# A change to a kernel

A Trainium2 kernel in raw Bass. Each change is traced through the code before it is run; then its result is given, and at the end why.

## The inputs

From the reference program:

~~~python
D_MODEL = 1024
BATCH = 1
SEQ = 256
DEPTH = 2
HEAD_DIM = 64
ATTN_Q_HEADS = 8
ATTN_KV_HEADS = 2
ATTN_GROUP = ATTN_Q_HEADS // ATTN_KV_HEADS
ATTN_WIDTH = ATTN_Q_HEADS * HEAD_DIM
ATTN_KV_WIDTH = ATTN_KV_HEADS * HEAD_DIM
WINDOW = 128
ATTN_BLOCK = 128
RWKV_HEADS = 8
RWKV_WIDTH = RWKV_HEADS * HEAD_DIM
DECAY_LORA = 64
ICLR_LORA = 64
GATE_LORA = 128
RWKV_SIZES = (RWKV_WIDTH, RWKV_WIDTH, RWKV_WIDTH, DECAY_LORA, ICLR_LORA, GATE_LORA)
RWKV_COLS = sum(RWKV_SIZES)
RWKV_LN_EPS = 64e-5
RET_HEADS = 8
RET_WIDTH = RET_HEADS * HEAD_DIM
RET_CHUNK = 128
ROPE_BASE = 10000.0
N_BRANCH = 3
IN_SIZES = (ATTN_WIDTH, ATTN_KV_WIDTH, ATTN_KV_WIDTH, RWKV_COLS,
            RET_WIDTH, RET_WIDTH, RET_WIDTH, RET_WIDTH, N_BRANCH * D_MODEL)
IN_WIDTH = sum(IN_SIZES)
D_FF = -((-8 * D_MODEL) // (3 * 256)) * 256
NORM_EPS = 1e-6
DEPTH_2 = 1
MIX_WIDTH = D_MODEL
MLSTM_WIDTH = MIX_WIDTH // 2
MLSTM_HEADS = 4
MLSTM_HEAD_DIM = MLSTM_WIDTH // MLSTM_HEADS
MLSTM_CHUNK = 128
def setup_inputs(seed=0):
    out = dict(first_inputs(seed))
    for name, value in second_inputs(seed + 1).items():
        if name != "x":
            out[name + "_2"] = value
    return out
def setup_inputs(seed=0):
    import zlib
    import numpy as np
    out = dict(_drawn_inputs(seed))
    spreads = {}
    factors = {'attn_q_norm_g': 8.0,
     'attn_k_norm_g': 8.0,
     'attn_sinks': 29.424,
     'rwkv_w2': 8.0,
     'rwkv_k_k': 7.343,
     'rwkv_k_a': 4.51,
     'rwkv_lnx_g': 4.644,
     'rwkv_lnx_b': 4.991,
     'b_ada_2': 2.696,
     'g_mix_2': 5.49,
     'conv_qk_b_2': 34.292,
     'mlstm_norm_g_2': 8.0,
     'conv_hy_b_2': 3.012,
     'hy_freq_2': 5.851,
     'hyena_norm_g_2': 8.0,
     'g_ffn_2': 5.645,
     'g_final_2': 8.007}
    for name, (base, spread) in spreads.items():
        noise = np.random.default_rng([zlib.crc32(name.encode()), seed]).standard_normal(out[name].shape)
        drawn = base * np.exp(spread * noise) if base else spread * noise
        out[name] = jnp.asarray(drawn.astype(out[name].dtype))
    for name, factor in factors.items():
        out[name] = (out[name] * factor).astype(out[name].dtype)
    return out
~~~

## The kernel

This version passes the check below. Parts that the changes do not touch are left out, as marked.

~~~python
import math
from contextlib import ExitStack
import numpy as np
import concourse.bass as bass
import concourse.mybir as mybir
from concourse.alu_op_type import AluOpType as ALU
F32 = mybir.dt.float32
U32 = mybir.dt.uint32
F32R = mybir.dt.float32r
ACT = mybir.ActivationFunctionType
AX = mybir.AxisListType.X
P = 128
T = 256
# ... lines 14 to 17 left out
HD = 64
HEADS = 8
HB = HEADS * HD // P
# ... lines 21 to 29 left out
B_AK, B_AV, B_R, B_K, B_V, B_LORA, B_GD, B_AQ, B_RQ, B_RK, B_RV, B_RG, B_GATE = (
# ... lines 31 to 43 left out
Q_ADA = [30, 35, 36, 37, 38, 39]
# ... lines 45 to 54 left out
for _s, _q in list(zip(S_ADA, Q_ADA)) + [(_s, _q[-1]) for _s, _q in zip(S_MIX, Q_MIX)]:
# ... lines 56 to 64 left out
SIDES = (slice(0, HD), slice(HD, P))
# ... lines 66 to 68 left out
def taken_at(l, q):
    per_layer = sum(b == BY_ACT[q] for b in BY_ACT)
    return per_layer * l + sum(b == BY_ACT[q] for b in BY_ACT[:q + 1])
# ... lines 72 to 79 left out
def part_count(l, n, half=1):
    before = sum(2 if m in TILED else 1 for m in SPLIT if m < n)
    again = half if (l, n) == (0, 1) else l > 0 or n > 1
    return FIRST_PARTS - 1 + PARTS * l + before + (half + 1 if n in TILED else 1) + again
def low_count(l, n, half=1):
    return part_count(l, n, half) + (half if (l, n) == (0, 2) else l > 0 or n > 2)
C_ID, C_ONES, C_BD, C_PERM, C_DUP, C_COS, C_SIN = 0, 128, 256, 384, 512, 768, 1024
# ... lines 87 to 92 left out
C_N = C_HALF + 2
# ... lines 94 to 98 left out
P2_GMIX, P2_GFFN, P2_GFIN, P2_BIN, P2_BG, P2_CQW, P2_CQB, P2_CHW, P2_CHB, P2_MN, P2_HBIAS, P2_HN, P2_HY = (
    0, 8, 16, 24, 52, 56, 80, 88, 124, 136, 140, 148, 152)
P2_N = 155
# ... lines 102 to 107 stand in the diff
    c = np.zeros((P, C_N), np.float32)
    p, f = np.arange(P)[:, None], np.arange(P)[None, :]
    c[:, C_ID:C_ID + P] = p == f
# ... lines 111 to 124 stand in the diff
        c[:, at:at + P] = (p // (2 * m) == f // (2 * m)) & (p // m % 2 == 0) & (f // m % 2 == 1)
    for n, keep in enumerate([p > f, p <= f, p < f, p <= f]):
        c[:, C_GRAM + n * P:C_GRAM + (n + 1) * P] = keep
    c[:, C_CAUSAL:C_CAUSAL + P] = np.where(f <= p, 0, NEG)
    c[:, C_BAND:C_BAND + P] = np.where(f > p, 0, NEG)
    c[:, C_BAND + P:C_BAND + 2 * P] = np.where(f <= p, 0, NEG)
    c[:, C_SEL:C_SEL + N_ADA] = p % 32 == np.arange(N_ADA)[None, :]
    c[:, C_HALF:C_HALF + 2] = p // (BLOCK // 2) % 2 == np.arange(2)[None, :]
    gamma = np.log1p(-np.power(2.0, -5.0 - np.arange(HEADS, dtype=np.float64)))[None, :, None]
    diff = np.arange(T)[None, None, :] - np.arange(P)[:, None, None]
    dec = np.where(diff >= 0, np.exp(gamma * np.maximum(diff, 0)), 0) * HD ** -0.5
    decay = np.concatenate([dec, dec[:, :, :P]], axis=2).astype(np.float32)
    return c, decay.reshape(P, HEADS * 3 * P)
def second_constants():
    c = np.zeros((P, D_N), np.float32)
    t, k = np.arange(T, dtype=np.float64), np.arange(T, dtype=np.float64) + 0.5
    ang = 2 * np.pi * t[:, None] * k[None, :] / (2 * T)
    fwd = np.stack([np.cos(ang), np.sin(ang)], axis=1)
    c[:, D_CS:D_CS + 1024] = fwd.reshape(TT, P, 512).transpose(1, 0, 2).reshape(P, 1024)
    inv = np.stack([np.cos(ang.T), np.sin(ang.T)], axis=1) / T
# ... lines 145 to 153 left out
    z = np.concatenate([tl, np.cos(bands * w), -np.sin(bands * w)], axis=-1)
# ... lines 155 to 169 left out
    return np.concatenate(parts, axis=1)
# ... lines 171 to 184 left out
    return np.concatenate(parts, axis=1)
def build(nc, io):
    ctx = ExitStack()
    with ctx:
# ... lines 189 to 200 left out
        con = sb("con", [P, C_N])
        proj = sb("proj", [P, 60, T])
# ... lines 203 to 206 left out
        work = sb("work", [P, 16640])
        small = sb("small", [P, 64])
        tri = sb("tri", [P, 2 * TT * HEADS * P])
# ... lines 210 to 214 left out
        PS = ctx.enter_context(nc.psum_tensor("PS", [P, 8, 512], F32))
# ... lines 216 to 230 left out
        def banks(at, n, *dims):
            v = PS[:, at:at + n, :].rearrange("p a b -> p (a b)")
            if dims:
                m = 1
                for d in dims:
                    m *= d
                v = v[:, 0:m]
            if len(dims) == 2:
                v = v.rearrange("p (a b) -> p a b", b=dims[1])
            if len(dims) == 3:
# ... lines 241 to 247 stand in the diff
        LM, Q1 = (tri[:, n * TT * HEADS * P:(n + 1) * TT * HEADS * P].rearrange("p (u s) -> p u s", s=P) for n in range(2))
        Q0 = w_(0, TT * HEADS, P)
        LP = proj[:, B_K:B_K + 4, :].rearrange("p a b -> p (a b)").rearrange("p (c i) -> p c i", i=BLOCK)
# ... lines 251 to 254 left out
        GM = w_(9216, HEADS, 3 * P)
        SHIFT = w_(0, RW_BLOCKS, T)
        VTOK, BKT = w_(13312, TT, 512), w_(14336, 2, 512)
        RHS, U, ST = w_(2048, HEADS, HD), w_(2560, HEADS, HD), w_(15872, HB, 2, HD)
        MID, SC, MIDE = small[:, 0:8].rearrange("p (a b) -> p a b", b=TT), small[:, 8:12], small[:, 12:16]
        MX, MM, SK, SUM, NEG_MAX = (small[:, c:c + 8] for c in range(16, 56, 8))
        ATS, SCO, PT = w_(0, 5, T), w_(9216, 1024), w_(10240, HEADS, P)
        KDUP, VATT = w_(1280, 2, T), w_(1792, TT, P)
        DEC, SM = tri[:, 0:HEADS * 3 * P].rearrange("p (h s) -> p h s", s=3 * P), w_(3072, HEADS, 3 * P)
        ROT = w_(12288, HB, T)
# ... lines 265 to 303 left out
        block_done = sem("block_done")
# ... lines 305 to 310 left out
        act_taken, dve_taken, silu_ready = sem("act_taken"), sem("dve_taken"), sem("silu_ready")
# ... lines 312 to 314 left out
        names = """z_ready lora_in lora_done lora_out kk_sq kk_ss kk_std kk_rs kk_wide cum_ready exps_ready gram_in bonus_in bonus_ss
            bonus_out tok_ready tok_out gm_zero pool_made gram_ready gram_taken l_ready l_taken lm_zero q1_zero q1_ready tq_ready q0_ready qt_ready w1_ready w1_masked dq_ready
            rhs_ready rhs_out u_ready u_out y_ready y_out s_ready st_ready ln_in ln_ss ln_std ln_rs ln_wide ob_ready
            att_sq att_ss att_std att_rs att_wide att_qk att_tr att_kv sc_ready sc_max sc_exp p_ready pt_ready pt_out oa_ready oa_out
            rot_ready rot_out vr_ready vr_out dec_loaded rs_ready rs_out oc_psum oc_out oc_sq oc_ss oc_std oc_rs oc_wide oc_ready""".split()
        L = {n: sem(n) for n in names}
        (z_ready, lora_in, lora_done, lora_out, kk_sq, kk_ss, kk_std, kk_rs, kk_wide, cum_ready, exps_ready, gram_in, bonus_in, bonus_ss,
         bonus_out, tok_ready, tok_out, gm_zero, pool_made, gram_ready, gram_taken, l_ready, l_taken, lm_zero, q1_zero, q1_ready, tq_ready, q0_ready, qt_ready, w1_ready, w1_masked, dq_ready,
         rhs_ready, rhs_out, u_ready, u_out, y_ready, y_out, s_ready, st_ready, ln_in, ln_ss, ln_std, ln_rs, ln_wide, ob_ready,
         att_sq, att_ss, att_std, att_rs, att_wide, att_qk, att_tr, att_kv, sc_ready, sc_max, sc_exp, p_ready, pt_ready, pt_out, oa_ready, oa_out,
         rot_ready, rot_out, vr_ready, vr_out, dec_loaded, rs_ready, rs_out, oc_psum, oc_out, oc_sq, oc_ss, oc_std, oc_rs, oc_wide, oc_ready) = (L[n] for n in names)
# ... lines 326 to 345 left out
        def hrow(h):
            return slice(HD * (h % 2), HD * (h % 2) + HD)
        def matrix(t, h):
            return HEADS * t + HEADS // 2 * (h % 2) + h // 2
# ... lines 350 to 417 left out
        extra_halves = (con[:, 256:256 + SLOT // 2], hT[:, :, :].rearrange("p k t -> p (k t)"))
# ... lines 419 to 439 left out
        S = {n: again[i - 1] if 0 < i <= len(again) else sem(n) for i, n in enumerate(names2)}
# ... lines 441 to 460 left out
        XH2 = rounded("xh2", "con", 256, [KD, T])
# ... lines 462 to 466 left out
        HIGH2 = {n: [rounded(f"high2_{n}_{i}", home, column, [2, 512])[:, :, :] for i, (home, column) in enumerate(at)]
# ... lines 468 to 470 left out
        def second_sync(sp, load, by_rows):
# ... lines 472 to 521 left out
            for half, dst in enumerate(extra_halves):
# ... lines 523 to 550 left out
        def second_tensor(pe):
# ... lines 552 to 561 left out
            def unread(bank, times=1):
                for _ in range(times):
                    nt.matmul(PS[:, bank, 0:T], ones, con[:, 0:T], start=True, stop=True)
# ... lines 565 to 666 left out
            def mlstm():
# ... lines 668 to 676 left out
                for n, src in enumerate((AA, EMR)):
# ... lines 678 to 864 left out
            def turned(e):
# ... lines 866 to 986 left out
        def second_scalar(act):
# ... lines 988 to 1025 left out
            def filter_spectra(lo, hi):
                for i in range(lo, hi):
                    o, s, kt = i // 4, i // 2 % 2, i % 2
                    act.wait_ge(kf_ready, i + 1)
                    na.activation(KF[:, kt, o, s, :], PS[:, 4 + i % 4, :], ACT.Copy).then_inc(kf_out, 1)
# ... lines 1031 to 1041 left out
            na.activation(XH2[:, :, :], hT[:, :, :], ACT.Copy).then_inc(xh2_ready, 1)
# ... lines 1043 to 1069 left out
            for t in range(TT):
                na.activation(VT2[:, t, :], PS[:, 4 + t, :], ACT.Copy).then_inc(m_out, 1)
# ... lines 1072 to 1076 left out
            na.activation(COLS, PS[:, 5, 0:32], ACT.Copy).then_inc(m_out, 1)
# ... lines 1078 to 1084 left out
            for o in range(2):
                for t in range(TT):
                    act.wait_ge(z_tr, 2 * o + t + 1)
                    na.activation(ZTOK[:, t, :], PS[:, 6 + t if o else (7, 0)[t], :], ACT.Copy).then_inc(z_out, 1)
# ... lines 1089 to 1108 left out
            na.activation(IG.rearrange("p a b -> p (a b)"), PS[:, 4, 0:32], ACT.Copy).then_inc(ix_out, 1)
            for n, row in enumerate((GATE_ROW, GAIN_ROW)):
                act.wait_ge(rows_made, n + 1)
                na.activation(row, banks(4, 2, 1024), ACT.Copy).then_inc(rows_taken, 1)
            with act.Fori(0, EXPERTS) as e:
# ... lines 1114 to 1116 left out
                na.activation(HTE, PS[:, 4, :], ACT.Copy).then_inc(ht_out, 1)
# ... lines 1118 to 1129 left out
        def second_vector(dve):
            nv = nc.vector
            count = [0]
            def link(ins):
                count[0] += 1
                ins.then_inc(vec2, 1)
                dve.wait_ge(vec2, count[0])
# ... lines 1137 to 1321 left out
            def route():
# ... lines 1323 to 1353 left out
                for a, src in enumerate((IDXF, VAL)):
# ... lines 1355 to 1366 left out
            def experts():
# ... lines 1368 to 1372 left out
                def staged(lo, hi, bank):
                    return nv.tensor_tensor(XS[:, lo:hi, :], banks(bank, 1, KD, PAIR * CAP)[:, lo:hi, :],
# ... lines 1375 to 1391 left out
                for n, (lo, hi) in enumerate(((0, FIRST_K), (FIRST_K, KD))):
# ... lines 1393 to 1451 left out
        def _(sp):
# ... lines 1453 to 1462 left out
            for l in range(LAYERS):
                for n in range(LAYER_SLOTS):
# ... lines 1465 to 1477 left out
                    elif n < N_PROJ // 2:
                        by_rows(io["w_in"][l][:, IN_ORDER[n]:IN_ORDER[n] + 512], s, 512)
                        if (l, n) == (0, 1):
                            sp.dma_start(con[:, C_BD:], io["constants"][:, C_BD:]).then_inc(con_loaded, 16)
# ... lines 1482 to 1495 left out
        def _(pool):
# ... lines 1497 to 1499 left out
            for l in range(LAYERS):
# ... lines 1501 to 1510 left out
                cos = con[:, C_COS:C_COS + T].unsqueeze(1).broadcast_to([P, HB, T])
                for n, at in enumerate((B_RQ, B_RK)):
                    x = proj[:, at:at + HB, :]
                    pool.wait_ge(rot_ready, n + 1)
                    pool.tensor_tensor(x, x, cos, ALU.mult).then_inc(pool_made, 1)
                pool.wait_ge(oc_out, 1)
                pool.tensor_tensor(GATED, proj[:, B_RQ:B_RQ + HB, :], proj[:, B_RG:B_RG + HB, :], ALU.mult).then_inc(pool_made, 1)
# ... lines 1518 to 1522 left out
        def _(pe):
# ... lines 1524 to 1528 left out
            def taken(l, q):
                if q >= 2:
                    pe.wait_ge(act_taken if BY_ACT[q - 2] else dve_taken, taken_at(l, q - 2))
                elif l:
                    pe.wait_ge(dve_taken, taken_at(l - 1, LAYER_BLOCKS + q - 2))
            def ada(l, n):
                q, s = Q_ADA[n], S_ADA[n] % RING
                pe.wait_ge(ring_full[s], full(l, S_ADA[n]))
                taken(l, q)
                for k in range(KD):
                    j = 32 * (k % 4)
                    mm = nt.matmul(PS[j:j + 32, bank(l, q), :], cond[:, k, 32 - n:64 - n], ring[:, s, 512 * k:512 * (k + 1)],
                                   start=(k < 4), stop=(k >= 4))
                mm.then_inc(block_done, 1)
            def ada_columns(l):
                taken(l, Q_COLS)
                pe.wait_ge(dve_taken, taken_at(l, Q_ADA[-1]))
                for b in range(4):
                    mm = nt.matmul(PS[:, bank(l, Q_COLS), N_ADA * b:N_ADA * (b + 1)], mod_rows[:, P * b:P * (b + 1)], con[:, C_SEL:C_SEL + N_ADA],
# ... lines 1548 to 1602 left out
            def split_product(l, q, n, weight, high_x, low_x, kn, n_blocks=2, low_at=None, last_at=None, total_of=None):
# ... lines 1604 to 1607 left out
                for b in range(n_blocks):
                    out = PS[:, bank(l, q), T * b:T * (b + 1)]
                    late = b == 0 and low_at is not None
                    for k in range(kn):
# ... lines 1612 to 1614 left out
                        if last_at is not None and k in (0, kn - 4):
                            pe.wait_ge(dve_taken, taken_at(l, q - 3 if k == 0 else q - 1))
# ... lines 1617 to 1693 left out
            def head_columns(bank, src, blocks, signal):
                half = head_step(blocks)
                for b in range(blocks):
                    for t in range(TT):
                        c = 2 * half * (TT * b + t)
                        mm = beside(PS[:, bank, c:c + 2 * half], src[:, b, P * t:P * (t + 1)], bd[:, HD - half:HD + half])
# ... lines 1700 to 1734 left out
            def rwkv_decayed():
                pe.wait_ge(gram_in, 1)
                for n, src in enumerate((AT, KK)):
# ... lines 1738 to 1742 left out
            def rwkv_triangles(t):
# ... lines 1744 to 1747 left out
                for h in range(HEADS):
# ... lines 1749 to 1752 left out
            def rwkv_blocks_transposed(t):
# ... lines 1754 to 1758 left out
                for i in range(HEADS):
                    mm = nt.transpose(PS[:, 6 + i // 4, P * (i % 4):P * (i % 4 + 1)], Q1[:, HEADS * t + i, :], ident)
                mm.then_inc(tq_ready, 1)
            def rwkv_grams(t):
                cols = slice(P * t, P * (t + 1))
# ... lines 1764 to 1777 stand in the diff
                              start=True, stop=True).then_inc(gram_ready, 1)
            def rwkv_levels(l):
                ada(l, 0)
                pe.wait_ge(q0_ready, GROUPS)
                pe.wait_ge(gram_taken, HEADS)
                for lev in range(BASE_LEVEL, LEVELS):
                    last = lev == LEVELS - 1
                    for pair in range(0, GROUPS, 2):
# ... lines 1786 to 1794 left out
                        for g in (pair, pair + 1):
# ... lines 1796 to 1799 left out
                            for i in range(4):
                                bk, c = 2 + 2 * (g % 2) + i // 2, 2 * P * (i % 2)
                                w, q = W1S[:, 4 * (g % 2) + i, :], Q1[:, 4 * g + i, :]
                                mm = beside(every_other(PS[:, bk, c:c + P], lev, 1), q, every_other(w, lev, 1))
# ... lines 1804 to 1818 stand in the diff
                    if t:
# ... lines 1820 to 1836 stand in the diff
                    nt.matmul(out, U[:, h, :], GM[:, h, 0:P], start=True, stop=False)
                    mm = nt.matmul(out, VTOK[:, t, HD * h:HD * (h + 1)], GM[:, h, 2 * P:3 * P], start=False, stop=(t == 0))
                    if t:
                        mm = nt.matmul(out, ST[:, h // 2, h % 2, :], AR[:, h // 2, t, 1, :], start=False, stop=True)
                mm.then_inc(y_ready, 1)
                if t == 0:
                    for h in range(HEADS):
                        out = PS[hrow(h), 2, HD * (h // 2):HD * (h // 2 + 1)]
# ... lines 1845 to 1851 stand in the diff
                pe.wait_ge(l_taken, GROUPS)
                head_columns(2, ATS, HB + 1, att_ss)
                pe.wait_ge(tok_out, 4)
# ... lines 1855 to 1862 left out
                for kv in range(2):
                    mm = nt.matmul(PS[:, 5, T * kv:T * (kv + 1)], con[:, C_DUP + P * kv:C_DUP + P * (kv + 1)], proj[:, B_AK, :],
# ... lines 1865 to 1868 left out
                for r, (t, heads) in enumerate(ROUNDS):
                    w = P * (t + 1)
                    for n, h in enumerate(heads):
# ... lines 1872 to 1884 left out
                    for n, h in enumerate(heads):
                        kv = h // 4
                        for j in range(t + 1):
                            mm = nt.matmul(PS[hrow(h), 4, P * (h // 2):P * (h // 2 + 1)], VATT[:, j, HD * kv:HD * (kv + 1)],
                                           PT[:, n * (t + 1) + j, :], start=(j == 0), stop=(j == t))
                    mm.then_inc(oa_ready, 1)
            def rwkv_norm_and_retention(l):
                def scores(lo, hi):
                    for i in range(lo, hi):
# ... lines 1894 to 1897 left out
                        nt.matmul(PS[:, bk, 0:T], proj[o, B_RK + b, 0:P], proj[o, B_RQ + b, :], start=True, stop=True)
                        nt.matmul(PS[:, bk, T:T + P], proj[o, B_RK + b, P:T], proj[o, B_RQ + b, P:T], start=True, stop=True)\
                            .then_inc(rs_ready, 1)
                pe.wait_ge(rot_out, 2)
                scores(0, 2)
# ... lines 1903 to 1909 stand in the diff
                mm.then_inc(vr_ready, 1)
# ... lines 1911 to 1917 stand in the diff
                head_rows(6, X2, HB, ln_wide)
                pe.wait_ge(rs_out, 5)
                for h in range(HEADS):
                    if h == 4:
                        pe.wait_ge(rs_out, HEADS)
                    o, b = hrow(h), h // 2
                    bk, c = 2 + b // 2, T * (b % 2)
                    nt.matmul(PS[o, bk, c:c + T], VRET[:, 0, HD * h:HD * (h + 1)], SM[:, h, 0:T], start=True, stop=False)
                    mm = nt.matmul(PS[o, bk, c + P:c + T], VRET[:, 1, HD * h:HD * (h + 1)], SM[:, h, T:T + P], start=False, stop=True)
# ... lines 1927 to 1934 left out
            def mix(l, br, lo, hi):
                src, at, ready = ((proj, B_AQ, oa_out), (Y, 0, ob_ready), (proj, B_RQ, oc_ready))[br]
# ... lines 1937 to 2024 left out
            pe.wait_ge(dve_taken, taken_at(LAYERS - 1, LAYER_BLOCKS - 1))
# ... lines 2026 to 2028 left out
        def _(act):
            na = nc.scalar
            def proj_out(l, lo, hi):
                for q in range(lo, hi):
                    act.wait_ge(block_done, done(l, q))
                    f = ACT.Copy
# ... lines 2035 to 2039 left out
            def high_weights(l, *slots):
                for n in slots:
# ... lines 2042 to 2047 left out
                    na.activation(high(n)[:, w], ring[:, n % RING, w], ACT.Copy).then_inc(high_ready, 1)
            def second_highs():
                act.wait_ge(ring_full[1], full(0, 1))
                for c in (0, 256):
                    na.activation(first_columns(high(1), c, c + 256), first_columns(ring[:, 1, :], c, c + 256), ACT.Copy).then_inc(high_ready, 1)
            def tile_highs(l, *qs):
                for q in qs:
# ... lines 2055 to 2062 left out
                    for b in range(2):
                        c = tile_columns(q, b)
                        w = ring[:, n % RING, :].rearrange("p (k c) -> p k c", c=512)[:, :, c:c + P]
                        ins = na.activation(tile_high(q, b).rearrange("p (k c) -> p k c", c=P), w, ACT.Copy)
                    ins.then_inc(high_ready, 1)
            def norm_groups(m):
                act.wait_ge(group_sums, m + 1)
                na.activation(SQ[:, 0, :], PS[:, 3, 0:T], ACT.Copy).then_inc(group_taken, 1)
# ... lines 2071 to 2077 left out
            def lora_outputs():
                for n, (dst, col) in enumerate(((X1, PL_W0), (AT, PL_A0))):
# ... lines 2080 to 2084 left out
                for n in range(2):
                    na.activation(GT[:, 2 * n:2 * n + 2, :].rearrange("p a b -> p (a b)"), PS[:, 6 + n, :], ACT.Copy).then_inc(lora_out, 1)
            def rwkv_prep():
# ... lines 2088 to 2090 left out
                for t in range(TT):
                    na.activation(VTOK[:, t, :], PS[:, 4 + t, :], ACT.Copy).then_inc(tok_out, 1)
# ... lines 2093 to 2099 left out
            def rwkv_decayed():
                act.wait_ge(tok_ready, 2)
                for n in range(2):
                    na.activation(BKT[:, n, :], PS[:, 6 + n, :], ACT.Copy).then_inc(tok_out, 1)
            def rwkv_blocks_transposed(t):
                act.wait_ge(tq_ready, t + 1)
# ... lines 2106 to 2111 stand in the diff
                    act.dma_start(tri[:, 0:HEADS * 3 * P], io["decay"]).then_inc(dec_loaded, 16)
                for odd in range(2):
                    na.activation(RHS[:, odd::2, :], banks(6 + odd, 1, HB, HD), ACT.Copy).then_inc(rhs_out, 1)
                act.wait_ge(u_ready, t + 1)
                na.activation(U[:, :, :].rearrange("p a b -> p (a b)"), PS[:, 2, :], ACT.Copy).then_inc(u_out, 1)
                act.wait_ge(y_ready, t + 1)
                na.activation(Y[:, :, P * t:P * (t + 1)], banks(3, 1, HB, P), ACT.Copy).then_inc(y_out, 1)
            def rwkv_norm():
                act.wait_ge(vr_ready, 1)
                for t in range(TT):
                    na.activation(VRET[:, t, :], PS[:, t, :], ACT.Copy).then_inc(vr_out, 1)
                act.wait_ge(ln_ss, 2)
                na.activation(LN_STAT, spaced(6, 4 * HB, head_step(HB)), ACT.Sqrt, bias=lnxc, scale=1.0 / HD).then_inc(ln_std, 1)
            def attention(l):
                act.wait_ge(att_ss, 1)
                na.activation(ATT_STAT, spaced(2, 4 * (HB + 1), head_step(HB + 1)), ACT.Sqrt, bias=epsc, scale=1.0 / HD).then_inc(att_std, 1)
                act.wait_ge(att_tr, 1)
                na.activation(VATT[:, :, :].rearrange("p a b -> p (a b)"), PS[:, 6, 0:T], ACT.Copy).then_inc(att_kv, 1)
# ... lines 2130 to 2132 left out
                na.activation(KDUP[:, :, :].rearrange("p a b -> p (a b)"), PS[:, 5, :], ACT.Copy).then_inc(att_kv, 1)
                proj_out(l, 21, 22)
                tile_highs(l, 24)
                for r, (t, heads) in enumerate(ROUNDS):
# ... lines 2137 to 2148 left out
                    na.activation(PT[:, :, :].rearrange("p a b -> p (a b)"), banks(6, 2), ACT.Copy).then_inc(pt_out, 1)
# ... lines 2150 to 2152 left out
                    na.activation(proj[:, B_AQ + b0:B_AQ + b1, P * t:P * (t + 1)],
                                  PS[:, 4, P * b0:P * b1].rearrange("p (a b) -> p a b", b=P), ACT.Copy).then_inc(oa_out, 1)
            def retention():
                act.wait_ge(oc_psum, 1)
                na.activation(proj[:, B_RQ:B_RQ + HB, :].rearrange("p a b -> p (a b)"), banks(2, 2), ACT.Copy).then_inc(oc_out, 1)
                act.wait_ge(oc_ss, 1)
                na.activation(OC_STAT, spaced(2, 4 * HB, head_step(HB)), ACT.Sqrt, bias=epsc, scale=1.0 / HD).then_inc(oc_std, 1)
            def ffn(l):
                for n in range(N_FFN // 2):
                    gate, up = Q_FFN + 2 * n, Q_FFN + 2 * n + 1
                    silu, hidden = (a.rearrange("p (a b) -> p a b", b=T) for a in (SILU[:, n % 2, :], HIDDEN[:, n % 2, :]))
                    if n == 0:
                        act.wait_ge(dve_taken, taken_at(l, gate))
# ... lines 2166 to 2169 left out
                    else:
                        act.wait_ge(dve_taken, taken_at(l, up - 2))
                        act.wait_ge(block_done, done(l, gate))
                        na.activation(silu, halves(l, gate)[0], ACT.Copy).then_inc(half_taken, 1)
                        act.wait_ge(dve_taken, taken_at(l, gate))
                        na.activation(silu, silu, ACT.Silu).then_inc(silu_ready, 1)
                    if n:
                        act.wait_ge(block_done, done(l, up))
                        na.activation(hidden, halves(l, up)[0], ACT.Copy).then_inc(half_taken, 1)
# ... lines 2179 to 2189 left out
            for lo, hi in FIRST_COLUMNS:
                if lo == 256:
                    act.dma_start(con[:, 0:C_BD], io["constants"][:, 0:C_BD]).then_inc(const_loaded, 16)
                    act.wait_ge(ring_full[0], full(0, 0))
                na.activation(first_columns(high_0, lo, hi), first_columns(ring[:, 0, :], lo, hi), ACT.Copy).then_inc(high_ready, 1)
# ... lines 2195 to 2203 left out
            for l in range(LAYERS):
# ... lines 2205 to 2240 left out
                proj_out(l, 19, 20)
                tile_highs(l, 21)
                attention(l)
# ... lines 2244 to 2249 stand in the diff
                retention()
                act.wait_ge(rot_out, 2)
                high_weights(l, S_OUT)
# ... lines 2253 to 2270 left out
            act.wait_ge(dve_taken, taken_at(LAYERS - 1, LAYER_BLOCKS - 1))
# ... lines 2272 to 2274 left out
        def _(dve):
            nv = nc.vector
            count = [0]
            def link(ins):
                count[0] += 1
                ins.then_inc(vec_order, 1)
                dve.wait_ge(vec_order, count[0])
# ... lines 2282 to 2301 left out
            def widened(wide, stat):
                c = stat.shape[1]
                w = wide.rearrange("p b t -> p (b t)").rearrange("p (c n) -> p c n", n=HD)
                return nv.tensor_copy(w, stat.unsqueeze(2).broadcast_to([P, c, HD]))
# ... lines 2306 to 2335 left out
            def scaled_tile(l, q):
                dve.wait_ge(block_done, done(l, q))
                nv.tensor_tensor(proj[:, 2 * q:2 * q + 2, :], banks(bank(l, q), 1, 2, T), rstd_wide, ALU.mult).then_inc(dve_taken, 1)
            def token_shift(l, at, blocks):
                q = (at + blocks - 1) // 2
                dve.wait_ge(dve_taken, taken_at(l, UNSCALED - 1))
                if BY_ACT[q]:
                    dve.wait_ge(act_taken, taken_at(l, q))
# ... lines 2344 to 2351 left out
            def rwkv_prep(l):
# ... lines 2353 to 2377 left out
                link(nv.tensor_tensor(KK, banks(2, 2, HB, T), KK, ALU.mult))
# ... lines 2379 to 2394 left out
            def rwkv_triangles(t):
                mask = con[:, C_GRAM:C_GRAM + P].bitcast(U32).unsqueeze(1).broadcast_to([P, 4, P])
                dve.wait_ge(lm_zero, 1)
                dve.wait_ge(l_ready, t + 1)
                for n in range(2):
                    nv.copy_predicated(LM[:, HEADS * t + 4 * n:HEADS * t + 4 * n + 4, :], mask, banks(4 + 2 * t + n, 1, 4, P)).then_inc(l_taken, 1)
            def diagonal_blocks(lo, hi):
                dve.wait_ge(l_taken, GROUPS)
                for n in range(lo, hi):
                    c = slice(BLOCK * n, BLOCK * (n + 1))
                    src = LM[c, :, c].rearrange("p u c -> p c u").unsqueeze(2).broadcast_to([BLOCK, BLOCK, 2, TT * HEADS])
                    nv.transpose(LP[c, :, :], src)
            def first_unknowns():
                link(nv.memset(XB, 0.0))
                for n in range(2):
                    ins = nv.tensor_copy(XB.rearrange("p i c -> p (i c)")[:, BLOCK // 2 * n:BLOCK // 2 * n + (BLOCK + 1) * (BLOCK // 2 - 1) + 1:BLOCK + 1],
                                         con[:, C_HALF + n:C_HALF + n + 1].broadcast_to([P, BLOCK // 2]))
# ... lines 2412 to 2426 left out
            def rwkv_grams(t):
                dve.wait_ge(gm_zero, 1)
                if t:
# ... lines 2430 to 2439 stand in the diff
                rows = PS[:, bank(l, Q_ADA[n]), :]
                if n == 0:
                    nv.tensor_copy(mod_rows[:, :], rows).then_inc(dve_taken, 1)
                else:
                    dve.wait_ge(dve_taken, taken_at(l, Q_ADA[n] - 1))
                    nv.tensor_tensor(mod_rows[:, :], rows, mod_rows[:, :], ALU.add).then_inc(dve_taken, 1)
            def ada_columns(l):
                dve.wait_ge(block_done, done(l, Q_COLS))
                m = MOD2[:, l, :, :]
                nv.tensor_tensor(m, PS[:, bank(l, Q_COLS), 0:4 * N_ADA].rearrange("p (n b) -> p n b", b=N_ADA), m, ALU.add).then_inc(dve_taken, 1)
            def rwkv_levels(l):
                ada_rows(l, 0)
                for lev in range(BASE_LEVEL, LEVELS):
                    at = C_LVL + P * (lev - BASE_LEVEL)
                    lm = con[:, at:at + P].unsqueeze(1).broadcast_to([P, 4, P])
                    for pair in range(0, GROUPS, 2):
                        for g in (pair, pair + 1):
                            dve.wait_ge(w1_ready, GROUPS * (lev - BASE_LEVEL) + g + 1)
# ... lines 2458 to 2463 stand in the diff
                            for side, q in enumerate((Q0, Q1) if lev < LEVELS - 1 else (Q0,)):
                                q = every_other(q[:, 4 * g:4 * g + 4, :], lev, 1 - side)
                                ins = nv.tensor_tensor(q, q, every_other(add[:, :, P * side:P * (side + 1)], lev, 1 - side), ALU.add)
                            ins.then_inc(qt_ready, 1)
            def rwkv_chunk(l, t):
                rwkv_grams(t)
# ... lines 2470 to 2476 stand in the diff
                        o = hrow(n)
# ... lines 2478 to 2488 stand in the diff
                dve.wait_ge(gram_in, 1)
                nv.tensor_tensor(ATS[:, 0:HB, :], q, q, ALU.mult).then_inc(att_sq, 1)
                nv.tensor_tensor(ATS[:, HB, :], kk, kk, ALU.mult).then_inc(att_sq, 1)
                tile_lows(l, 17, 18)
                dve.wait_ge(bonus_ss, 1)
                nv.tensor_tensor(r, banks(2, 2, HB, T), v, ALU.mult).then_inc(bonus_out, 1)
# ... lines 2495 to 2512 left out
                nv.scalar_tensor_tensor(q, q, par[:, PL_QN:PL_QN + 1], banks(2, 2, HB, T), ALU.mult, ALU.mult).then_inc(att_qk, 1)
# ... lines 2514 to 2519 left out
                for rnd, (t, heads) in enumerate(ROUNDS):
# ... lines 2521 to 2523 left out
                    mask = con[:, C_BAND:C_BAND + w] if t else con[:, C_CAUSAL:C_CAUSAL + P]
# ... lines 2525 to 2529 left out
                    link(nv.scalar_tensor_tensor(s, banks(2, 2, n, w), HD ** -0.5, mask.unsqueeze(1).broadcast_to([P, n, w]), ALU.mult, ALU.add))
# ... lines 2531 to 2545 left out
            def rotation(l, n):
                sin = con[:, C_SIN:C_SIN + T].unsqueeze(1).broadcast_to([P, HB, T])
# ... lines 2548 to 2554 stand in the diff
                def scores(lo, hi):
                    for i in range(lo, hi):
# ... lines 2557 to 2562 left out
                dve.wait_ge(y_out, 2)
                link(nv.scalar_tensor_tensor(Y, banks(6, 2, HB, T), -1.0 / HD, Y, ALU.mult, ALU.add))
                nv.tensor_tensor(X1, Y, Y, ALU.mult).then_inc(ln_in, 1)
                scores(2, 4)
                dve.wait_ge(ln_std, 1)
# ... lines 2568 to 2574 stand in the diff
                link(nv.tensor_tensor(Y, banks(6, 2, HB, T), Y, ALU.mult))
                nv.tensor_tensor(Y, Y, r, ALU.add).then_inc(ob_ready, 1)
                o = proj[:, B_RQ:B_RQ + HB, :]
# ... lines 2578 to 2587 left out
                nv.tensor_tensor(o, GATED, banks(2, 2, HB, T), ALU.mult).then_inc(oc_ready, 1)
                mix(l, 1, 3, 4)
                low_weights(l, S_OUT)
            def mix(l, br, lo, hi):
                for i in range(lo, hi):
# ... lines 2593 to 2596 left out
                    ps = banks(bank(l, q), 1, 2, T)
                    if br == 0:
                        nv.tensor_tensor(out, ps, gate, ALU.mult).then_inc(dve_taken, 1)
                    else:
                        link(nv.tensor_tensor(gate, ps, gate, ALU.mult))
                        if i == 0:
                            dve.wait_ge(dve_taken, taken_at(l, q - 1))
                        nv.tensor_tensor(out, out, gate, ALU.add).then_inc(dve_taken, 1)
                    if br == 2:
                        dve.wait_ge(dve_taken, taken_at(l, q))
# ... lines 2607 to 2612 left out
            def residual(l, q0, n, blocks, next_slots, m, gain):
                for i in range(n):
                    dve.wait_ge(block_done, done(l, q0 + i))
                    x = xT[:, blocks * i:blocks * (i + 1), :]
                    if is_wide(q0 + i):
                        first, second = halves(l, q0 + i)
                        link(nv.tensor_tensor(x, x, first, ALU.add))
                        nv.tensor_tensor(x, x, second, ALU.add).then_inc(dve_taken, 1)
                    else:
                        nv.tensor_tensor(x, x, banks(bank(l, q0 + i), 1, blocks, T), ALU.add).then_inc(dve_taken, 1)
                    dve.wait_ge(dve_taken, taken_at(l, q0 + i))
# ... lines 2624 to 2641 left out
            def ffn(l):
                for n in range(N_FFN // 2):
                    x, h = HIDDEN[:, n % 2, :].rearrange("p (a b) -> p a b", b=T), HID_H[:, 2 * n:2 * n + 2, :]
                    silu = SILU[:, n % 2, :].rearrange("p (a b) -> p a b", b=T)
                    if n >= 2:
                        dve.wait_ge(half_taken, HALVES * l + 2 * n - 2)
                        nv.tensor_tensor(silu, silu, halves(l, Q_FFN + 2 * n)[1], ALU.add).then_inc(dve_taken, 1)
                    dve.wait_ge(block_done, done(l, Q_FFN + 2 * n + 1))
                    if n == 0:
                        nv.tensor_tensor(x, banks(bank(l, Q_FFN + 1), 1, 2, T), rstd_wide, ALU.mult).then_inc(dve_taken, 1)
                        dve.wait_ge(dve_taken, taken_at(l, Q_FFN + 1))
                        dve.wait_ge(silu_ready, SILUS * l + 1)
                        link(nv.tensor_tensor(x, x, silu, ALU.mult))
                    else:
                        dve.wait_ge(half_taken, HALVES * l + 2 * n - 1)
                        nv.tensor_tensor(x, x, halves(l, Q_FFN + 2 * n + 1)[1], ALU.add).then_inc(dve_taken, 1)
                        dve.wait_ge(dve_taken, taken_at(l, Q_FFN + 2 * n + 1))
                        if n == 1:
                            dve.wait_ge(act_taken, taken_at(l, Q_FFN + 2))
# ... lines 2661 to 2677 left out
            for n, (lo, hi) in enumerate(FIRST_COLUMNS):
# ... lines 2679 to 2685 left out
            for l in range(LAYERS):
# ... lines 2687 to 2724 left out
                nv.tensor_tensor(SILU[:, 0, :].rearrange("p (a b) -> p a b", b=T), banks(bank(l, Q_FFN), 1, 2, T), rstd_wide, ALU.mult)\
                    .then_inc(dve_taken, 1)
# ... lines 2727 to 2734 left out
            dve.wait_ge(dve_taken, taken_at(LAYERS - 1, LAYER_BLOCKS - 1))
# ... lines 2736 to 2766 left out
~~~

## The check

Each version is built for the chip and then run in the instruction-level simulator with its race detector on. The run must end, and the outputs must be finite and agree with the reference within bounds. A version can fail by a data race, a semaphore race, a deadlock, NaN or inf, wrong values, a read of memory that it has not written, or a refusal by the build. The simulator fills memory that was never written with NaN and refuses most reads of bytes that still belong to an earlier tile.

## Change 1, to the kernel above

~~~diff
--- before.py
+++ after.py
@@ -102,6 +102,7 @@
 BESIDE_SOFTMAX = [[(22, 0), (22, 1), (23, 0), (23, 1)], [(24, 1), (25, 0), (25, 1)], [(26, 1), (27, 0), (27, 1)]]
 BESIDE_COPY = [[(24, 0)], [(26, 0)], [(28, 0)]]
 SOLVED = [8, 8, 14, 16, 18, 20, BLOCK - 1]
+GRAM_HEADS = [2, 3, 0, 1, 6, 7, 4, 5]
 SCORE_HEADS = [0, 2, 3, 1, 4, 6, 7, 5]
 ROUNDS = [(0, [0, 2, 4, 6, 1, 3, 5, 7]), (1, [0, 2, 1, 3]), (1, [4, 6, 5, 7])]
 def layer_constants():
@@ -111,14 +112,13 @@
     c[:, C_ONES:C_ONES + P] = 1
     c[:, C_BD:C_BD + P] = p // HD == f // HD
     half = HD // 2
-    same = p // HD == f // HD
-    c[:, C_PERM:C_PERM + P] = np.where(same & (p == f + half), -1.0, 0) + np.where(same & (p == f - half), 1.0, 0)
     for kv in range(2):
         c[:, C_DUP + kv * P:C_DUP + (kv + 1) * P] = p == kv * HD + f % HD
     inv = (1.0 / (np.float32(10000.0) ** (np.arange(half, dtype=np.float32) * np.float32(2.0) / HD))).astype(np.float32)
     ang = np.arange(T, dtype=np.float32)[None, :] * inv[:, None]
     c[:, C_COS:C_COS + T] = np.tile(np.cos(ang), (P // half, 1))
-    c[:, C_SIN:C_SIN + T] = np.tile(np.sin(ang), (P // half, 1))
+    turned = np.where(p // half % 2 == 0, -1, 1)
+    c[:, C_SIN:C_SIN + T] = np.tile(np.sin(ang), (P // half, 1)) * turned
     for n in range(BASE_LEVEL, LEVELS):
         m = 1 << n
         at = C_LVL + (n - BASE_LEVEL) * P
@@ -241,7 +241,6 @@
                 v = v.rearrange("p (a b c) -> p a b c", b=dims[1], c=dims[2])
             return v
         ident, ones, bd = con[:, C_ID:C_ID + P], con[:, C_ONES:C_ONES + P], con[:, C_BD:C_BD + P]
-        perm = con[:, C_PERM:C_PERM + P]
         epsc, lnxc, onec = bias[:, 0:1], bias[:, 1:2], bias[:, 2:3]
         X1, X2, X3 = (w_(n * 1024, HB, T) for n in range(3))
         W1S = w_(2048, HEADS, P)
@@ -1764,14 +1763,13 @@
                 if t == 0:
                     pe.wait_ge(tok_out, 4)
                     pe.wait_ge(oa_out, 3)
-                else:
-                    pe.wait_ge(rot_out, 1)
-                    pe.wait_ge(y_out, 1)
-                    pe.wait_ge(st_ready, 1)
-                for h in range(HEADS):
+                for i, h in enumerate(GRAM_HEADS):
                     bk = 2 + h % 2 + 2 * (h // 2 % 2)
-                    if h >= 4:
-                        pe.wait_ge(gram_taken, 8 * t + h - 3)
+                    if i >= 4:
+                        pe.wait_ge(gram_taken, 8 * t + i - 3)
+                    if t and i == 2:
+                        pe.wait_ge(y_out, 1)
+                        pe.wait_ge(st_ready, 1)
                     o, b = hrow(h), h // 2
                     nt.matmul(PS[:, bk, 0:P], AT[o, b, cols], AR[o, b, t, 1, :], start=True, stop=True)
                     nt.matmul(PS[:, bk, P:3 * P], KK[o, b, cols], AR[o, b, t, :, :].rearrange("p a b -> p (a b)"),
@@ -1804,15 +1802,10 @@
                                 if not last:
                                     mm = beside(every_other(PS[:, bk, c + P:c + 2 * P], lev, 0), w, every_other(q, lev, 0))
                             mm.then_inc(dq_ready, 1)
-            def rotate(at):
-                for b in range(2):
-                    mm = nt.matmul(PS[:, 4 + b, :], perm, proj[:, at + 2 * b:at + 2 * b + 2, :].rearrange("p a b -> p (a b)"), start=True, stop=True)
-                mm.then_inc(rot_ready, 1)
             def rwkv_chunk(l, t):
                 if t:
                     rwkv_grams(1)
                     ada(l, 3)
-                    ada(l, 4)
                     pe.wait_ge(gram_taken, 2 * HEADS)
                 for h in [0, 2, 4, 6, 1, 3, 5, 7]:
                     out = PS[:, 6 + h % 2, HD * (h // 2):HD * (h // 2 + 1)]
@@ -1820,17 +1813,14 @@
                         beside(out, AR[:, h // 2, t, 0, :], ST[:, h // 2, h % 2, :], stop=False)
                     mm = beside(out, GM[:, h, P:2 * P], VTOK[:, t, HD * h:HD * (h + 1)], start=(t == 0))
                 mm.then_inc(rhs_ready, 1)
+                ada(l, 4 if t else 1)
                 if t == 0:
-                    ada(l, 1)
                     pe.wait_ge(qt_ready, GROUPS * (LEVELS - BASE_LEVEL))
                 pe.wait_ge(rhs_out, 2 * (t + 1))
                 for h in range(HEADS):
                     mm = beside(PS[:, 2, HD * h:HD * (h + 1)], Q0[:, matrix(t, h), :], RHS[:, h, :])
                 mm.then_inc(u_ready, 1)
-                if t == 0:
-                    rotate(B_RQ)
-                else:
-                    rotate(B_RK)
+                ada(l, 5 if t else 2)
                 pe.wait_ge(u_out, t + 1)
                 for h in range(HEADS):
                     out = PS[hrow(h), 3, P * (h // 2):P * (h // 2 + 1)]
@@ -1845,7 +1835,6 @@
                         nt.matmul(out, BKT[:, 0, HD * h:HD * (h + 1)], U[:, h, :], start=True, stop=False)
                         mm = nt.matmul(out, BKT[:, 1, HD * h:HD * (h + 1)], VTOK[:, 0, HD * h:HD * (h + 1)], start=False, stop=True)
                     mm.then_inc(s_ready, 1)
-                    ada(l, 2)
             def attention(l):
                 pe.wait_ge(att_sq, 2)
                 pe.wait_ge(bonus_out, 1)
@@ -1903,7 +1892,7 @@
                 pe.wait_ge(y_out, 2)
                 head_sums(6, Y, ln_ss)
                 scores(2, 4)
-                pe.wait_ge(dve_taken, taken_at(l, Q_ADA[4]))
+                pe.wait_ge(dve_taken, taken_at(l, Q_ADA[5]))
                 for t in range(TT):
                     for b in range(HB):
                         mm = nt.transpose(PS[:, t, P * b:P * (b + 1)], proj[:, B_RV + b, P * t:P * (t + 1)], ident)
@@ -1911,7 +1900,6 @@
                 pe.wait_ge(ln_in, 1)
                 head_columns(6, X1, HB, ln_ss)
                 pe.wait_ge(vr_out, 2)
-                ada(l, 5)
                 scores(4, HEADS)
                 ada_columns(l)
                 pe.wait_ge(ln_rs, 1)
@@ -2106,6 +2094,14 @@
                 for n in range(2):
                     g = 2 * t + n
                     na.activation(Q0[:, 4 * g:4 * g + 4, :].rearrange("p a b -> p (a b)"), PS[:, 6 + n, :], ACT.Copy).then_inc(q0_ready, 1)
+            def halves_turned(n):
+                at = (B_RQ, B_RK)[n]
+                if n:
+                    act.wait_ge(rot_out, 1)
+                for c in range(0, P, 32):
+                    f = c + 32 if c % HD == 0 else c - 32
+                    ins = na.activation(ROT[c:c + 32, :, :], proj[f:f + 32, at:at + HB, :], ACT.Copy)
+                ins.then_inc(rot_ready, 1)
             def rwkv_chunk(t):
                 act.wait_ge(rhs_ready, t + 1)
                 if t == 0:
@@ -2244,6 +2240,8 @@
                 proj_out(l, 28, 30)
                 rwkv_blocks_transposed(0)
                 rwkv_blocks_transposed(1)
+                halves_turned(0)
+                halves_turned(1)
                 rwkv_chunk(0)
                 rwkv_chunk(1)
                 rwkv_norm()
@@ -2430,10 +2428,10 @@
                     dve.wait_ge(y_ready, 1)
                     dve.wait_ge(s_ready, 1)
                 mask = con[:, C_GRAM + P:C_GRAM + 4 * P].bitcast(U32)
-                for h in range(HEADS):
-                    if h == 5:
+                for i, h in enumerate(GRAM_HEADS):
+                    if i == 4:
                         dve.wait_ge(gm_zero, 2)
-                    dve.wait_ge(gram_ready, 8 * t + h + 1)
+                    dve.wait_ge(gram_ready, 8 * t + i + 1)
                     nv.copy_predicated(GM[:, h, :], mask, PS[:, 2 + h % 2 + 2 * (h // 2 % 2), 0:3 * P]).then_inc(gram_taken, 1)
             def ada_rows(l, n):
                 dve.wait_ge(block_done, done(l, Q_ADA[n]))
@@ -2458,6 +2456,8 @@
                             nv.tensor_tensor(W1S[:, 4 * (g % 2):4 * (g % 2) + 4, :], banks(6 + g % 2, 1, 4, P), lm, ALU.mult).then_inc(w1_masked, 1)
                         i = (lev - BASE_LEVEL) * 2 + pair // 2
                         mix(l, 0, i, i + 1)
+                        if i in (1, 3):
+                            rotation(l, i // 2)
                         for g in (pair, pair + 1):
                             dve.wait_ge(dq_ready, GROUPS * (lev - BASE_LEVEL) + g + 1)
                             add = banks(2 + 2 * (g % 2), 2, 4, 2 * P)
@@ -2470,7 +2470,7 @@
                 if t == 0:
                     rwkv_levels(l)
                     ada_rows(l, 1)
-                    rotation(l, 0)
+                    ada_rows(l, 2)
                     dve.wait_ge(s_ready, 1)
                     dve.wait_ge(gm_zero, 3)
                     for n in range(2):
@@ -2478,11 +2478,10 @@
                         ins = nv.tensor_tensor(ST[o, :, n, :], PS[o, 2, 0:HB * HD].rearrange("p (a b) -> p a b", b=HD),
                                                SC[o, :].unsqueeze(2).broadcast_to([HD, HB, HD]), ALU.mult)
                     ins.then_inc(st_ready, 1)
-                    ada_rows(l, 2)
                 else:
                     ada_rows(l, 3)
                     ada_rows(l, 4)
-                    rotation(l, 1)
+                    ada_rows(l, 5)
             def attention(l):
                 q, kk = proj[:, B_AQ:B_AQ + HB, :], proj[:, B_AK, :]
                 dve.wait_ge(act_taken, taken_at(l, 9))
@@ -2548,7 +2547,7 @@
                 x = proj[:, (B_RQ, B_RK)[n]:(B_RQ, B_RK)[n] + HB, :]
                 dve.wait_ge(act_taken, taken_at(l, 17))
                 dve.wait_ge(rot_ready, n + 1)
-                link(nv.tensor_tensor(ROT, banks(4, 2, HB, T), sin, ALU.mult))
+                link(nv.tensor_tensor(ROT, ROT, sin, ALU.mult))
                 dve.wait_ge(pool_made, n + 1)
                 nv.tensor_tensor(x, x, ROT, ALU.add).then_inc(rot_out, 1)
             def rwkv_norm_and_retention(l):
@@ -2568,7 +2567,6 @@
                 link(nv.reciprocal(LN_STAT, LN_STAT))
                 widened(X2, LN_STAT).then_inc(ln_rs, 1)
                 link(nv.tensor_tensor(Y, Y, GT, ALU.mult))
-                ada_rows(l, 5)
                 scores(4, HEADS)
                 ada_columns(l)
                 dve.wait_ge(ln_wide, 1)
~~~

### Trace

1. The diff, in order.
- Adds `GRAM_HEADS = [2, 3, 0, 1, 6, 7, 4, 5]`.
- `layer_constants`: `C_PERM` is no longer filled, and `C_SIN` gains a sign per half head.
- `build`: the name `perm` goes.
- PE `rwkv_grams`: new head order, no `rot_out` wait, `y_out`/`st_ready` waits moved to `i == 2` (PSUM banks 2 to 5).
- PE `rwkv_chunk`: `rotate` goes; `ada(1)`/`ada(2)` sit in chunk 0 and `ada(3)`, `ada(4)`, `ada(5)` in chunk 1.
- PE norm: the wait before the VRET transposes moves from `Q_ADA[4]` to `Q_ADA[5]`; `ada(l, 5)` leaves.
- ACT: `halves_turned(n)` copies quadrants of proj to `ROT` and raises `rot_ready`.
- DVE: grams in the new order, `rotation` inside `rwkv_levels`, `ada_rows` moved, `ROT` multiplied in place.

2. Is the rotation the same arithmetic? The old matrix gave `out[f] = -x[f+32]` in the first half of a head and `+x[f-32]` in the second. The copies run c = 0, 32, 64, 96 with f = 32, 0, 96, 64. `turned` is -1 for p in 0-31 and 64-95, +1 elsewhere. So ROT*sin matches on all 128 partitions. `p` has shape (P,1), so the product broadcasts over (P,T). The only printed use of `C_SIN` is `rotation`, and the cosine is untouched.

3. Are the copies legal? Each takes 32 partitions starting at 0, 32, 64 or 96, within one quadrant on either side, SBUF to SBUF, fp32. Dim 0 steps one row and later dims stay in the row, as the Trainium skill's SBUF page requires of operands. The DVE multiply has `ROT` and `sin` both starting at partition 0, so its two SBUF inputs share a quadrant.

4. Is proj written before ACT reads it? `halves_turned(0)` has no wait of its own. It follows `act.wait_ge(tq_ready, t + 1)` for t = 1. RQ and RK are early projection blocks: `rotation` treats `act_taken` for block 17 as covering them, while `proj_out(l, 28, 30)` precedes on ACT. PE's `taken(l, q)` for q = 28, 29 waits for blocks 26 and 27, counted in order, before the PE work that raises `tq_ready`. ACT waiting on that later PE increment therefore orders block 17 and earlier before the read, provided PE issues the transposes after those blocks, as the matching ACT order indicates.

5. The ROT handshake by hand. n = 0: four ACT copies, the last increments `rot_ready` to 1; ACT is strict FIFO. Pool waits for 1, multiplies RQ by cos in place, and raises `pool_made` to 1. DVE waits for `rot_ready` 1, multiplies ROT through `link`, waits for `pool_made` 1, adds into RQ, and raises `rot_out` to 1. Pool overwrites RQ only after ACT has read it. n = 1: ACT waits for `rot_out` 1 before rewriting ROT, after DVE's last read. Then the counts go to 2. All `rot_ready` increments now come from ACT alone, so each wait has one meaning.

6. Can ROT's bytes be live when ACT writes earlier? ROT is work 12288 to 13312. GM is 9216 to 12288 (8*384 = 3072) and VTOK begins at 13312; neither meets it. Q0 is 0 to 2048, W1S 2048 to 3072, BKT from 14336, ST from 15872. Buffers read in chunk 1, such as AT, KK and AR, could not share it in the old order either, which wrote ROT in chunk 0. A buffer used only in the triangular solve would have been finished before Q1 is transposed and `tq_ready` raised. Lines 251 to 254 are left out, so other aliases cannot be read; the printed ones are clear.

7. Does `rotation` in the levels block anything? PE and DVE use GROUPS = 4, two pairs per level. i is (lev - BASE)*2 + pair//2, and `mix(l, 0, i, i + 1)` numbers its four blocks by it; 32-wide diagonal blocks in P = 128 leave two levels, so i = 0, 1, 2, 3. `rotation(0)` falls at i = 1, `rotation(1)` at i = 3. At i = 1 DVE waits for ACT's first copies, which need only `tq_ready` 2, raised before PE enters the levels. ACT then waits for `rot_out` 1. In the old program ACT's next instruction waited for `rhs_ready` 1, which PE raises after the levels, so nothing in the levels needs ACT past that point. At i = 3 `rot_ready` 2 needs only `rot_out` 1. Pool must have reached its cosine products; its waits in lines 1501 to 1510 are left out. No cycle appears in the printed lines.

8. Gram banks: bk = 2 + h%2 + 2*(h//2%2) gives 4, 5, 2, 3, 4, 5, 2, 3. At t = 1, i = 0 and 1 write banks 4 and 5 with no new wait. Their last readers are DVE's additions in the levels, and PE waited for `qt_ready` at GROUPS*(LEVELS - BASE_LEVEL) in chunk 0. The rotate that also used them is gone, which is why the `rot_out` wait may go. Before i = 2 (bank 2) come `y_out` 1 and `st_ready` 1, covering the ACT read of bank 3 and the DVE read of bank 2. At i = 4 the wait is 8 + 4 - 3 = 9, the release of i = 0 in the same bank; at i = 7 it is 12, the release of i = 3. At t = 0, i = 4 waits for 1. `tok_out` 4 and `oa_out` 3 still stand in front of i = 0. DVE consumes in the same order with 8t + i + 1.

9. GM zeroing: the old code waited for `gm_zero` 2 at h = 5, so 1 covers heads 0 to 4. The first four now are 2, 3, 0, 1; at i = 4 (head 6) the wait for 2 is made. Nothing is read too early. At t = 1, GM is overwritten only after `y_ready` 1 and `s_ready` 1.

10. The ada sequence. PE order is 0 | 1, 2 | 3, 4, 5, that is q = 30, 35, 36, 37, 38, 39, still ascending, as `block_done` counts need. `ada(2)`, q = 36, waits for 34, taken in the levels. `ada(4)` waits for 36, taken by `ada_rows(2)` in chunk 0. `ada(5)` waits for 37, taken by `ada_rows(3)`, which DVE runs after its grams. DVE's order is 1, 2, then 3, 4, 5, matching. `ada_rows(2)` now precedes DVE's `s_ready` wait; PE issues `ada(2)` before waiting for `u_out`, and that needs only ACT. No cycle.

11. VRET transposes write banks 0 and 1, whose bank-sharing blocks 38 and 39 must be read. The wait for `Q_ADA[5]` covers 39 and, by count, 38. `ada_columns` follows `vr_out` 2 on PE and still waits for `Q_ADA[-1]`; DVE dropped its later `ada_rows(5)` accordingly. Later `scores` still start after `rot_out` 2, and grams(1) banks were released through `gram_taken` 16.

12. Weighing. No printed line gives a fault. The riskiest access is ACT's earlier write of ROT and its unguarded read of proj, closed by `act.wait_ge(tq_ready, t + 1)` and, for the second pass, `act.wait_ge(rot_out, 1)`. What remains is the unseen aliases of work 12288 and Pool's unseen waits. The forecast is that the version passes.

Verdict before the run: it passes the check (chance of passing: 85 in 100).

### Result

The version passed the check. It also gave the right result on a Trainium2 chip.

## Why change 1 passed

A near version failed with a data race:

~~~text
RaceCondition: Single-core race (core 0)
WRITE(work) without proper synchronization with prior op WRITE(work) which is Pool instruction #11, but this WRITE is only synchronized with Pool instructions through #10.
Prior Instruction I-812 :  PL Memset wait:S[block_done]>=33 out=[dt.float32@work_set+11264:[[16640, 128], [1, 1024]]] mode=Const constant=0  update:S[gm_zero]++1
Current Instruction I-12136 : DVE CopyPredicated wait:S[gram_ready]>=5 out=[dt.float32@work_set+11520:[[16640, 128], [1, 384]]] in=[dt.uint32@con_set+1664:[[2440, 128], [1, 384]], dt.float32@PS_set+2048:[[4096, 128], [1, 384]]]  update:S[gram_taken]++1
~~~

From that version to this one:

~~~diff
--- before.py
+++ after.py
@@ -2430,5 +2430,5 @@
                 mask = con[:, C_GRAM + P:C_GRAM + 4 * P].bitcast(U32)
                 for i, h in enumerate(GRAM_HEADS):
-                    if h == 5:
+                    if i == 4:
                         dve.wait_ge(gm_zero, 2)
                     dve.wait_ge(gram_ready, 8 * t + i + 1)
~~~

The change alters the order in which DVE writes the heads of `GM`, and Pool zeroes that region in pieces. The message gives the second piece: `work` 11264 to 12288, Pool instruction #11, raising `gm_zero`. By `GM = w_(9216, HEADS, 3 * P)`, head h starts at 9216 + 384h. Head 4 ends at 11136; head 5 covers 11136 to 11520 and head 6 begins at 11520. Heads 5, 6 and 7 therefore need `gm_zero` 2.

In the kernel before the change the order was 0 to 7, so `if h == 5:` came before all three. In `GRAM_HEADS`, heads 6 and 7 come at i = 4 and 5, and head 5 only at i = 7. This version waits at `if i == 4:`, before head 6; the four earlier heads 2, 3, 0, 1 end by 9216 + 4·384 = 10752.

The near version kept `if h == 5:`. Its message names the CopyPredicated with `gram_ready` 5 and output 11520, from `PS_set+2048`, bank 4: i = 4, head 6. It is ordered with Pool only through #10, so its write races the memset. The deciding rule comes from the message: two writes to the same bytes by different engines, here Pool and DVE, need a wait that orders them. What the chip does with the near version was not run.

The trace in hindsight. The forecast was right. Step 9 decided it: it saw that the old wait stood before head 5 and that `i == 4` precedes head 6. It did not work out the memset boundary, which the message puts at 11264, inside head 5. 

Step 12 called the `ROT` write the riskiest access; the near run shows a break at the `GM` wait instead. Step 4 rested on the left-out engine choice per block and PE order, step 6 on a guess about unseen aliases, step 7 on Pool's left-out waits, step 10 on the left-out block numbers that `mix` takes in the levels, and step 11 on left-out bank assignments. The pass settles those doubts for the simulator, and the chip run gave the right result.

To carry over. When a loop over buffer slices is reordered, recheck each wait tied to one loop value: it must come before the first slice, in the new order, that touches the region it guards.
